# A change to a kernel

A Trainium2 kernel in Tile. Each change is traced through the code before it is run; then its result is given, and at the end why.

## The inputs

From the reference program:

~~~python
D_MODEL = 1024
BATCH = 1
SEQ = 1024
DEPTH = 2
CTX_LEN = 256
GRID_W = 64
HEAD_DIM = 64
D_MIX = D_MODEL
D_LRU = D_MIX // 2
LRU_BLOCKS = D_LRU // HEAD_DIM
LRU_BLOCK = D_LRU // LRU_BLOCKS
LRU_CONV_W = 4
LRU_PAD = (2, 1)
LRU_C = 8.0
GA_HEADS = D_MIX // 4 // HEAD_DIM
GA_KV = GA_HEADS // 2
WA_HEADS = D_MIX // 4 // HEAD_DIM
WA_KV = WA_HEADS // 2
WINDOW = 128
Q_BLOCK = 128
D_FF = 2816
FFN_CONV_W = 3
FFN_PAD = (1, 1)
ROPE_BASE = 10000.0
EPS = 1e-6
NEG_INF = -1e30
ATTN_SCALE = HEAD_DIM ** -0.5
IN_SPLITS = (D_LRU, D_LRU, GA_HEADS * HEAD_DIM, GA_KV * HEAD_DIM, GA_KV * HEAD_DIM,
             WA_HEADS * HEAD_DIM, WA_KV * HEAD_DIM, WA_KV * HEAD_DIM)
D_IN = sum(IN_SPLITS)
kernel_name = "hymba_style_rglru_gqa_swa_convffn_dit"
_drawn_inputs = setup_inputs
def setup_inputs(seed: int = 0) -> dict:
    key = jax.random.key(seed)
    ks = jax.random.split(key, 26)
    f32 = jnp.float32
    def nrm(k, shape, s):
        return jax.random.normal(k, shape, f32) * s
    u = jax.random.uniform(ks[12], (DEPTH, 2, D_LRU), f32, 0.9, 0.999)
    a0 = u ** (1.0 / LRU_C)
    lam = jnp.log(a0) - jnp.log1p(-a0)
    return {
        "x": nrm(ks[0], (BATCH, SEQ, D_MODEL), 1.0),
        "c": nrm(ks[1], (BATCH, D_MODEL), 1.0),
        "ctx": nrm(ks[2], (BATCH, CTX_LEN, D_MODEL), 1.0),
        "c_ctx": nrm(ks[3], (D_MODEL,), 1.0),
        "w_mod": nrm(ks[4], (DEPTH, D_MODEL, 6 * D_MODEL), 0.5 * D_MODEL ** -0.5),
        "b_mod": nrm(ks[5], (DEPTH, 6 * D_MODEL), 0.02),
        "norm1_g": 1.0 + nrm(ks[6], (DEPTH, D_MODEL), 0.05),
        "w_in": nrm(ks[7], (DEPTH, D_MODEL, D_IN), D_MODEL ** -0.5),
        "lru_conv_w": nrm(ks[8], (DEPTH, LRU_CONV_W, D_LRU), LRU_CONV_W ** -0.5),
        "lru_conv_b": nrm(ks[9], (DEPTH, D_LRU), 0.01),
        "lru_w_a": nrm(ks[10], (DEPTH, 2, LRU_BLOCKS, LRU_BLOCK, LRU_BLOCK), LRU_BLOCK ** -0.5),
        "lru_b_a": nrm(ks[11], (DEPTH, 2, D_LRU), 0.01),
        "lru_w_x": nrm(ks[13], (DEPTH, 2, LRU_BLOCKS, LRU_BLOCK, LRU_BLOCK), LRU_BLOCK ** -0.5),
        "lru_b_x": nrm(ks[14], (DEPTH, 2, D_LRU), 0.01),
        "lru_lam": lam,
        "ga_q_norm_g": 1.0 + nrm(ks[15], (DEPTH, HEAD_DIM), 0.05),
        "ga_k_norm_g": 1.0 + nrm(ks[16], (DEPTH, HEAD_DIM), 0.05),
        "wa_sink": nrm(ks[17], (DEPTH, WA_HEADS), 0.5),
        "w_out": nrm(ks[18], (DEPTH, D_MIX, D_MODEL), D_MIX ** -0.5),
        "norm2_g": 1.0 + nrm(ks[19], (DEPTH, D_MODEL), 0.05),
        "w_up": nrm(ks[20], (DEPTH, D_MODEL, 2 * D_FF), D_MODEL ** -0.5),
        "ffn_conv_w": nrm(ks[21], (DEPTH, FFN_CONV_W, 2 * D_FF), FFN_CONV_W ** -0.5),
        "ffn_conv_b": nrm(ks[22], (DEPTH, 2 * D_FF), 0.01),
        "w_down": nrm(ks[23], (DEPTH, D_FF, D_MODEL), D_FF ** -0.5),
        "final_norm_g": 1.0 + nrm(ks[24], (D_MODEL,), 0.05),
    }
def setup_inputs(seed=0):
    import zlib
    import numpy as np
    out = dict(_drawn_inputs(seed))
    spreads = {}
    factors = {'lru_b_a': 45.345,
     'lru_b_x': 24.375,
     'ga_q_norm_g': 8.0,
     'ga_k_norm_g': 8.0,
     'wa_sink': 64.0,
     'norm2_g': 3.007,
     'ffn_conv_b': 8.0}
    for name, (base, spread) in spreads.items():
        noise = np.random.default_rng([zlib.crc32(name.encode()), seed]).standard_normal(out[name].shape)
        drawn = base * np.exp(spread * noise) if base else spread * noise
        out[name] = jnp.asarray(drawn.astype(out[name].dtype))
    for name, factor in factors.items():
        out[name] = (out[name] * factor).astype(out[name].dtype)
    return out
~~~

## The kernel

This version passes the check below. Parts that the changes do not touch are left out, as marked.

~~~python
import math
from contextlib import ExitStack
import numpy as np
import concourse.bass as bass
import concourse.tile as tile
from concourse import mybir
F32 = mybir.dt.float32
F32R = mybir.dt.float32r
BF16 = mybir.dt.bfloat16
AF = mybir.ActivationFunctionType
OP = mybir.AluOpType
AX = mybir.AxisListType
P = 128
D = 1024
KT = D // P
SEQ = 1024
CTX = 256
TOK = SEQ + CTX
DEPTH = 2
HD = 64
DFF = 2816
NH = DFF // P
EPS = 1e-6
CHUNKS = {"c": (0, CTX), "A": (CTX, 512), "B": (CTX + 512, 512), "B0": (CTX + 512, 256), "B1": (CTX + 768, 256)}
PAD = 1288
PC, PL = 2, 260
NROW = 116
O_N1, O_N2, O_CW, O_CB, O_BA, O_BX, O_LAM, O_BM, O_FG = 0, 8, 16, 32, 36, 44, 52, 60, 108
SB0 = 16640
SB_END = 229368
class Region:
    def __init__(self, b, base, size):
        self.b, self.base, self.size, self.at = b, base, size, 0
    def take(self, name, shape, dtype=F32):
        t = self.b.sb(name, shape, dtype, self.base + self.at)
        n = int(np.prod(shape[1:])) * (2 if dtype == BF16 else 4)
# ... lines 37 to 42 stand in the diff
        self.n = 0
        self.ps_i = {}
    def sb(self, name, shape, dtype, off):
        self.n += 1
        return self.nc.alloc_sbuf_tensor_at(f"{name}_{self.n}", list(shape), dtype, offset=off).ap()
    def bank(self, ring):
        i = self.ps_i.get(ring, 0)
        self.ps_i[ring] = i + 1
        return self.banks[ring[i % len(ring)]]
    def act(self, out, in_, func=AF.Copy, **kw):
        return self.nc.scalar.activation(out, in_, func, **kw)
    def mm(self, out, lhsT, rhs, start, stop):
        return self.nc.tensor.matmul(out, lhsT, rhs, start=start, stop=stop)
    def tr(self, out, in_, n=P):
        return self.nc.tensor.transpose(out, in_, self.ident[:n, :n])
    def stt(self, out, in0, scalar, in1, op0, op1, eng=None):
        return (eng or self.nc.vector).scalar_tensor_tensor(out, in0, scalar, in1, op0=op0, op1=op1)
    def split(self, hi, lo, src, pool_lo=False):
        self.act(hi, src)
        if pool_lo:
            self.nc.gpsimd.tensor_tensor(lo, src, hi.bitcast(F32), op=OP.subtract)
        else:
            self.nc.vector.tensor_sub(lo, src, hi.bitcast(F32))
    def gemm(self, out, terms):
        n = len(terms) * 3
        i = 0
        for (wh, wl), (xh, xl) in terms:
            for a, b in ((wh, xh), (wh, xl), (wl, xh)):
                self.mm(out, a, b, i == 0, i == n - 1)
                i += 1
    def layout(self):
        at = SB0
        def reg(size):
            nonlocal at
            r = Region(self, at, size)
            at += size
# ... lines 79 to 90 stand in the diff
        if off is None:
            off = self.W0 + (self.w_i % 6) * 4096
            self.w_i += 1
        return self.sb("w", [P, 1024], F32R, off)
    def rawslot(self):
        t = self.sb("raw", [P, 1024], F32, self.R0 + (self.r_i % 2) * 4096)
        self.r_i += 1
        return t
    def weight(self, src, kk, n, offs=(None, None), pool_lo=True):
        raw = self.rawslot()
        self.nc.sync.dma_start(raw.rearrange("p (k n) -> p k n", k=kk), src)
        hi, lo = self.wslot(offs[0]), self.wslot(offs[1])
        self.split(hi, lo, raw, pool_lo=pool_lo)
        return hi.rearrange("p (k n) -> p k n", k=kk), lo.rearrange("p (k n) -> p k n", k=kk)
    def xtile(self, k, ch):
        if ch == "c":
            t = self.sb("ac", [P, 2, CTX], F32R, self.A0 + (32 + k) * 2048)
            return t[:, 0], t[:, 1]
        i = (0 if ch == "A" else 16) + 2 * k
        return tuple(self.sb("a", [P, 512], F32R, self.A0 + (i + j) * 2048) for j in range(2))
    def xlo(self, k, ch):
        if ch == "c":
            return self.A0 + (32 + k) * 2048 + 1024
        return self.A0 + ((0 if ch == "A" else 16) + 2 * k + 1) * 2048
    def new_x(self, chunks):
        return {ch: [self.xtile(k, ch) for k in range(KT)] for ch in chunks}
    def constants(self):
        nc, io, rc = self.nc, self.io, self.rc
        cst = self.sb("cst", [P, 516 + 128], F32, self.X0)
        nc.sync.dma_start(cst, io["cst"])
        self.ident = rc.take("ident", [P, P])
        nc.vector.tensor_copy(self.ident, cst[:, 0:128])
        self.identb = rc.take("identb", [P, P], BF16)
        nc.vector.tensor_copy(self.identb, cst[:, 0:128])
        self.masks = rc.take("masks", [P, 4, P], BF16)
        nc.vector.tensor_copy(self.masks.rearrange("p a b -> p (a b)"), cst[:, 128:640])
        self.bm = rc.take("bm", [P, 4])
        nc.vector.tensor_copy(self.bm, cst[:, 640:644])
        self.ones = rc.take("ones", [P, 1])
        nc.vector.memset(self.ones, 1.0)
        self.ones32 = rc.take("ones32", [P, 32])
        nc.vector.memset(self.ones32, 1.0)
        self.epsc = rc.take("epsc", [P, 1])
        nc.vector.memset(self.epsc, EPS)
        self.rope_at = rc.base + rc.at
        rc.take("rope", [P, 8, 2, HD])
        self.pcol = [rc.take("pcol", [P, NROW]) for _ in range(DEPTH)]
        self.fcol = [rc.take("fcol", [P, 4, 44]) for _ in range(DEPTH)]
        self.mod = [rc.take("mod", [P, 6, 2, KT]) for _ in range(DEPTH)]
        self.gs = [rc.take("gs", [P, 2, 2, KT]) for _ in range(DEPTH)]
        self.cond = rc.take("cond", [P, KT, 32])
        self.lcol = rc.take("lcol", [P, DEPTH, 4, 8])
        self.qkg = [rc.take("qkg", [P, 2, HD]) for _ in range(DEPTH)]
        self.sink = [rc.take("sink", [P, 4]) for _ in range(DEPTH)]
        self.small = [rc.take("small", [P, 60]) for _ in range(4)]
        self.mt = [rc.take("mt", [P, 32]) for _ in range(3)]
    def load_x(self, ch):
        nc, io = self.nc, self.io
        c0, n = CHUNKS[ch]
# ... lines 150 to 165 left out
    def htiles(self):
        return [self.sb("h", [P, TOK], F32, self.H0 + k * 5120) for k in range(KT)]
# ... lines 168 to 171 left out
    def params_early(self):
        nc, io = self.nc, self.io
# ... lines 174 to 176 left out
        ps = self.bank((6,))
# ... lines 178 to 180 left out
    def params_load(self, l, o):
        nc, io = self.nc, self.io
        ra = self.sb("ra", [NROW, P], F32, o)
        rows = [(io["norm1_g"][l], O_N1, 8), (io["norm2_g"][l], O_N2, 8),
# ... lines 185 to 203 left out
        ps = self.bank((4,))
        self.tr(ps[:, :NROW], ra, NROW)
        self.act(self.pcol[l], ps[:, :NROW])
        ps = self.bank((5,))
# ... lines 208 to 235 left out
    def mod_step(self, l, step, raw=None):
        nc = self.nc
        j, k = divmod(step, KT)
        if raw is None:
            raw = self.rawslot()
# ... lines 241 to 251 left out
        ps = self.bank((6,))
# ... lines 253 to 264 left out
    def mod_rows(self, l, js, width, bufs):
        nc = self.nc
        pc = self.pcol[l]
        todo, raws = [], {}
        for j in js:
            cs = range(2 if j < 2 or l < DEPTH - 1 else 1)
            w = width // len(cs)
            todo += [(j, cs, w, c0, k) for c0 in range(0, D, w) for k in range(KT)]
        def load(i):
            if i >= len(todo):
                return
            j, cs, w, c0, k = todo[i]
            raws[i] = self.sb("mraw", [P, w], F32, bufs[i % len(bufs)])
            nc.sync.dma_start(raws[i], self.io["w_mod"][l][k * P:(k + 1) * P, j * D + c0:j * D + c0 + w])
        for i in range(len(bufs)):
            load(i)
        for i, (j, cs, w, c0, k) in enumerate(todo):
            yield
            raw = raws.pop(i)
            if k == 0:
                acc = [self.sb("macc", [P, w], F32, self.rope_at + 4 * w * c) for c in cs]
            for c in cs:
                col = self.cond[:, k, c:c + 1]
                if k == 0:
                    nc.vector.tensor_scalar(acc[c], raw, col, None, op0=OP.mult)
                else:
                    self.stt(acc[c], raw, col, acc[c], OP.mult, OP.add)
            load(i + len(bufs))
            if k < KT - 1:
                continue
            yield
            yield
            ng = w // P
            ps = self.bank((7,))
            for c in cs:
                for g in range(4):
                    o = (g % ng) * P
                    nc.tensor.matmul(ps[32 * g:32 * g + 32, c * P:(c + 1) * P], self.ones32,
                                     acc[c][:, o:o + P], start=True, stop=True, tile_position=(0, 32 * g))
            s = self.sb("ms", [P, 256], F32, self.rope_at)[:, :P * len(cs)]
            nc.vector.tensor_copy(s, ps[:, :P * len(cs)])
            yield
            ps = self.bank((7,))
            n0 = c0 // P
            for c in cs:
                self.tr(ps[:, c * P:(c + 1) * P], s[:, c * P:(c + 1) * P])
            for c in cs:
                v = ps[:, c * P:(c + 1) * P].rearrange("p (g r) -> p r g", g=4)[:, 0, :ng]
                m = self.mod[l][:, j, c, n0:n0 + ng]
                nc.vector.tensor_tensor(m, v, pc[:, O_BM + 8 * j + n0:O_BM + 8 * j + n0 + ng], op=OP.add)
                if j in (1, 4):
                    q = (O_N1 if j == 1 else O_N2) + n0
                    self.stt(self.gs[l][:, j // 4, c, n0:n0 + ng], m, 1.0, pc[:, q:q + ng], OP.add, OP.mult)
    def mod_fill(self):
        for s in (*range(16, 32), *range(40, 48)):
            self.mod_step(0, s, self.sb("mraw", [P, 1024], F32, self.X0 + 35872) if s < 32 else None)
            yield
    def rstd_from(self, out, v, t):
# ... lines 323 to 325 left out
        nc.vector.tensor_tensor(t, out, out, op=OP.mult)
        nc.vector.tensor_tensor(t, t, v, op=OP.mult)
        nc.vector.tensor_scalar(t, t, -0.5, 1.5, op0=OP.mult, op1=OP.add)
        nc.vector.tensor_tensor(out, out, t, op=OP.mult)
    def stats_add(self, ch, k):
        nc = self.nc
        c0, n = CHUNKS[ch]
        src = self.h[k][:, c0:c0 + n]
        if k < 2:
            acc = self.sb("acc", [P, n], F32, self.T0 + 2048 * k)
# ... lines 336 to 342 stand in the diff
            else:
                nc.vector.tensor_add(self.acc[0], self.acc[0], sq)
            if k == 6:
                nc.vector.tensor_add(self.acc[0], self.acc[0], self.acc[1])
    def stats_fin(self, ch):
        nc = self.nc
        n = CHUNKS[ch][1]
        nb = n // P
        ps = self.bank((6,))
        for b in range(nb):
            self.mm(ps[:, b:b + 1], self.acc[0][:, b * P:(b + 1) * P], self.ones, True, True)
        s = self.small[{"A": 0, "B": 1, "c": 2, "B0": 1, "B1": 2}[ch]]
        v, y, t = s[:, 0:nb], s[:, 8:8 + nb], s[:, 16:16 + nb]
# ... lines 356 to 368 stand in the diff
            self.stt(t, self.h[k][:, c0:c0 + n], self.gs[l][:, w, c, k:k + 1], bc[:, :n], OP.mult, OP.mult)
            hi, lo = x[k]
            if k in (2, 5):
                self.act(t, t, AF.Identity, bias=sh)
                self.act(hi, t)
                nc.gpsimd.tensor_tensor(lo, t, hi.bitcast(F32), op=OP.subtract)
                continue
            self.act(hi, t, AF.Identity, bias=sh)
            self.stt(lo, t, sh, hi.bitcast(F32), OP.add, OP.subtract)
    def stats(self, ch):
        for k in range(KT):
            self.stats_add(ch, k)
        return self.stats_fin(ch)
    def norm(self, l, w, ch, x):
        self.norm_apply(l, w, ch, x, self.stats(ch))
    def load_bd(self, l):
# ... lines 385 to 387 left out
        for a, name in ((0, "lru_w_a"), (1, "lru_w_x")):
            for o in range(2):
                for d in range(2):
                    src = self.io[name][l, d].rearrange("(t o) c e -> o c t e", o=2)[o]
                    nc.sync.dma_start(bd[64 * o:64 * o + 64, a, d, :, 64 * o:64 * o + 64], src)
        self.bd = bd
    def proj(self, l, i, ch, x, w, ring):
        n = CHUNKS[ch][1]
        ps = self.bank(ring)
        self.gemm(ps[:, :n], [((w[0][:, k], w[1][:, k]), x[ch][k]) for k in range(KT)])
        return i, ch, ps[:, :n]
    def lru_evac(self, l, i, ch, ps):
        ct, gate = divmod(i, 2)
        c0, n = CHUNKS[ch]
        if not gate:
            r = self.lru_raw(ct)
            p0 = PC if ch == "c" else PL + c0 - CTX
            self.act(r[:, p0:p0 + n], ps)
        else:
            self.act(self.lru_gate(ct)[:, c0:c0 + n], ps, AF.Gelu_apprx_tanh)
    def lslot(self, i, w=TOK):
        return self.sb("lru", [P, w], F32, self.X0 + i * 5120 + (32 if i else 0))
    def lru_raw(self, ct):
        if ct not in self.raws:
            r = self.raws[ct] = self.lslot(0, PAD)
            for a, b in ((0, 2), (258, 260), (1284, 1286)):
                self.nc.gpsimd.memset(r[:, a:b], 0.0)
        return self.raws[ct]
# ... lines 416 to 419 left out
    def lru_conv(self, l, ct):
        pc = self.pcol[l]
        r = self.raws[ct]
        u = self.lslot(1)
        cw = lambda i: pc[:, O_CW + 4 * i + ct:O_CW + 4 * i + ct + 1]
        for p0, c0, n in ((PC, 0, CTX), (PL, CTX, SEQ)):
            self.act(u[:, c0:c0 + n], r[:, p0:p0 + n], AF.Identity, bias=pc[:, O_CB + ct:O_CB + ct + 1],
                     scale=cw(2))
# ... lines 428 to 430 left out
    def lru(self, l, ct, u):
# ... lines 432 to 434 left out
        for d in range(2):
            j = 4 * d + ct
            A, B, C = (self.lslot(3 + (self.lru_i + q) % 4) for q in range(3))
# ... lines 438 to 462 left out
        c0 = 0 if l < DEPTH - 1 else CTX
# ... lines 464 to 468 left out
    def lru_weight(self, l, i, pool_lo=True):
# ... lines 470 to 474 left out
    def in_proj(self, l, x, wc, fillers):
        nc, io = self.nc, self.io
        need = l < DEPTH - 1
        win = io["w_in"][l].rearrange("(k p) n -> p k n", p=P)
        self.raws, self.gates, self.ya, self.lru_i = {}, {}, {}, 0
# ... lines 480 to 486 left out
        def load(grp):
            ex = {1: (self.X0, self.X0 + 35872), 3: (self.X0 + 10240, self.X0 + 14336)}
            wp[grp] = [self.weight(win[:, 4 * q:4 * q + 4, 1024 + 256 * grp:1280 + 256 * grp], 4, 256,
                                   ex[grp] if q and grp in ex else (None, None), pool_lo=grp != 1)
                       for q in range(2)]
        done = set()
        for ct in range(4):
            for i in (2 * ct, 2 * ct + 1):
# ... lines 495 to 498 left out
                for ch in ("A", "B", "c"):
                    if ch == "c" and i % 2 and not need:
                        continue
                    for i2 in ((0, 1, 2) if (i, ch) == (0, "A") else (i,)):
                        if (i2, ch) not in done:
                            done.add((i2, ch))
                            ps = self.proj(l, i2, ch, x, wc[i2], (i2,) if (i, ch) == (0, "A") else (3, 0, 1, 2))
                            if (ct, i2) == (0, 2):
                                late = ps
# ... lines 508 to 524 left out
        self.gk, self.gv = hs(6, [P, 10, P]), hs(7, [P, 10, P])
        for grp in range(4):
# ... lines 527 to 530 left out
            for tt in range(10):
# ... lines 532 to 537 left out
                for k in range(KT):
                    ah, al = (z[:, o:o + P] for z in x[ch][k])
                    wh, wl = (z[:, k % 4] for z in wp[grp][k // 4])
# ... lines 541 to 558 left out
        for _ in fillers:
            pass
    def rms_heads(self, l):
# ... lines 562 to 568 left out
        for i, (x, nh, o, n) in enumerate(sets):
            m = n * nh
            sq = self.sb("sq", [P, 512], F32, self.RT + 2048 * (i % self.RN))
# ... lines 572 to 590 left out
    def apply_rope(self, xs, nh):
        nc = self.nc
        i = 0
        for x, t, n in xs:
# ... lines 595 to 598 left out
            bc = lambda z, w: z.unsqueeze(2).to_broadcast([P, n, nh, w])
# ... lines 600 to 630 left out
        return self.sb("t2", [P, 512], dtype, self.TT + 2048 * (self.t2_i % 2))
    def prologue(self, l, kind, g, q, ctxq, unit):
# ... lines 633 to 641 left out
        for b in range(2):
            tt = b if ctxq else 2 + 2 * q + b
# ... lines 644 to 647 left out
        ps = self.bank((6, 7))
# ... lines 649 to 657 left out
        mt = self.mt[i]
        nkb = 1 if ctxq else 3 if not win else 2
        for h in range(2):
            for b in range(2):
# ... lines 662 to 666 left out
                else:
                    j = 2 * q + b
                    lo, hi = max(j - 1, 0), min(j + 1, 7)
# ... lines 670 to 696 left out
        ps = self.bank((6, 7))
# ... lines 698 to 702 left out
    def main(self, l, kind, g, q, ctxq, unit, mix, tick):
# ... lines 704 to 719 left out
        late = []
# ... lines 721 to 754 left out
        for _ in self.pend:
            pass
        self.pend = self.finish(kind, g, q, ctxq, O, late, mix)
    def finish(self, kind, g, q, ctxq, O, late, mix):
# ... lines 759 to 773 left out
        ch, o = ("c", 0) if ctxq else ("A", q * 256) if q < 2 else ("B", (q - 2) * 256)
        hi, lo = mix[ch][k]
# ... lines 776 to 790 left out
        self.units = []
# ... lines 792 to 802 left out
    def prep_all(self, l):
        for un in self.units:
# ... lines 805 to 809 left out
            unit = {"kv": self.kvs[idx]}
# ... lines 811 to 814 left out
    def attention(self, l, mix):
        units = self.units
        self.RT, self.RN = self.A0 + 30 * 2048, 2
        side = iter(())
        steps = 9
        def tick(left):
            i = self.cur
            next(side, None)
            if self.ready >= min(i + 3, len(units)):
                return
            need = (i + 2 - self.ready) * steps - self.done
            if i + 2 < len(units) and units[i + 1][:2] != units[i][:2]:
                need += 4
            for _ in range(max(2, -(-need // (left + 1)))):
                if self.ready >= min(i + 3, len(units)):
                    return
                r = self.ready
                with self.tc.high_priority(200):
                    next(self.preps, None)
                self.done = 0 if self.ready > r else self.done + 1
        self.done = 0
        for i, un in enumerate(units):
            self.cur = i
            while self.ready <= i:
                next(self.preps)
                self.done = 0
            self.main(l, *un, self.state[i], mix, tick)
            if i < 4:
                self.mix_lru(l, i, mix)
            if i == 4:
                side = self.load_window(l)
            if i == len(units) // 2 - 3:
                for _ in side:
                    pass
        for _ in self.pend:
            pass
    def mix_lru(self, l, ct, mix):
        for ch in mix:
            c0, n = CHUNKS[ch]
            hi, lo = mix[ch][ct]
            self.split(hi, lo, self.ya[ct][:, c0:c0 + n])
    def load_window(self, l):
# ... lines 857 to 864 left out
        nc.sync.dma_start(self.wq[0][:, q0:], self.wsp[0, q0:5].rearrange("t p n -> p t n"))
        nc.sync.dma_start(self.wq[1], self.wsp[0, 5:].rearrange("t p n -> p t n"))
        yield
        for w in ((self.wk[:, 2:6], 2, 4), (self.wk[:, 6:10], 6, 4)):
            self.apply_rope([w], 2)
            yield
        for t, n in ((2, 2), (4, 1), (5, 2), (7, 2), (9, 1)):
            self.apply_rope([(self.wq[t // 5][:, t % 5:t % 5 + n], t, n)], 4)
            yield
    def out_proj(self, l, mix, chunks):
# ... lines 875 to 880 stand in the diff
        def one(n, ch, w):
            c0, m = CHUNKS[ch]
            ps = self.bank((0, 1, 2, 3))[:, :m]
# ... lines 884 to 894 stand in the diff
                next(rows, None)
# ... lines 896 to 1003 stand in the diff
        t0 = c0 // P - 2
        fg = self.pcol[0]
        hg = []
        for k in range(KT):
            self.stats_add(ch, k)
            t = self.sb("hg", [P, 512], F32, self.A0 + 2048 * (k + (0 if ch == "A" else 8)) + (1024 if ch == "B1" else 0))
            t = t[:, :n]
            self.act(t, self.h[k][:, c0:c0 + n], AF.Copy, scale=fg[:, O_FG + k:O_FG + k + 1])
            hg.append(t)
        out = [self.sb("ot", [P, D], F32, self.A0 + 2048 * (16 + 2 * (t0 + b))) for b in range(n // P)]
        for half in range(2):
            for b in range(n // P):
                ps = self.bank((4, 5, 7))
                for q in range(4):
                    self.tr(ps[:, q * P:(q + 1) * P], hg[4 * half + q][:, b * P:(b + 1) * P])
                self.act(out[b][:, half * 512:half * 512 + 512], ps)
        y = self.stats_fin(ch)
        for b in range(n // P):
            o = out[b]
            nc.vector.tensor_scalar(o, o, y[:, b:b + 1], None, op0=OP.mult)
            r0 = c0 - CTX + b * P
            nc.sync.dma_start(self.io["out"][0, r0:r0 + P, :], o)
    def build(self, ctx):
        tc, nc, io = self.tc, self.nc, self.io
        pp = ctx.enter_context(tc.tile_pool(name="ps", bufs=1, space=bass.MemoryType.PSUM))
# ... lines 1029 to 1041 stand in the diff
        for k in range(KT):
            self.stats_add("A", k)
        loads = self.params_load(0, self.X0 + 4608)
        for s in range(16):
            next(loads, None)
            next(loads, None)
            if s == 7:
                for _ in loads:
                    pass
            self.mod_step(0, s, self.sb("mraw", [P, 1024], F32, self.X0 + 8704 + 4096 * (s % 5)))
            if s == 8:
                y = self.stats_fin("A")
            if s == 7:
                self.lru_cols(0)
        first = self.first_weights(0)
        x = self.new_x(("A", "B", "c"))
        self.norm_apply(0, 0, "A", x["A"], y)
        self.load_x("B")
        self.norm(0, 0, "B", x["B"])
        self.load_x("c")
        self.norm(0, 0, "c", x["c"])
        self.load_rope()
        for l in range(DEPTH):
            need = l < DEPTH - 1
            chunks = ("A", "B", "c") if need else ("A", "B")
            if l:
                first = self.first_weights(l)
# ... lines 1069 to 1079 stand in the diff
                self.load_rope()
            else:
                last(lambda ch: self.final(ch))
def host_constants():
    cst = np.zeros((P, 644), np.float32)
    cst[:, :128] = np.eye(P, dtype=np.float32)
    r, c = np.meshgrid(np.arange(P), np.arange(P), indexing="ij")
    neg = np.float32(-1e30)
    cst[:, 128:256] = np.where(c > r, neg, np.float32(0))
    cst[:, 256:512] = neg
# ... lines 1090 to 1093 left out
    t = np.arange(SEQ)
# ... lines 1095 to 1099 left out
_INS = ["x", "c", "ctx", "c_ctx", "w_mod", "b_mod", "norm1_g", "w_in", "lru_conv_w", "lru_conv_b", "lru_w_a",
        "lru_b_a", "lru_w_x", "lru_b_x", "lru_lam", "ga_q_norm_g", "ga_k_norm_g", "wa_sink", "w_out", "norm2_g",
        "w_up", "ffn_conv_w", "ffn_conv_b", "w_down", "final_norm_g"]
def kernel(**inputs):
# ... lines 1104 to 1106 left out
    arrays, io = {}, {}
    for name, a in [(n, inputs[n]) for n in _INS] + list(host_constants().items()):
        a = np.ascontiguousarray(a)
        arrays[f"in_{name}"] = a
        io[name] = nc.dram_tensor(f"in_{name}", a.shape, mybir.dt.from_np(a.dtype), kind="ExternalInput").ap()
    io["out"] = nc.dram_tensor("out_0", (1, SEQ, D), F32, kind="ExternalOutput").ap()
    with tile.TileContext(nc) as tc, ExitStack() as ctx:
        Builder(tc, io).build(ctx)
    r = run_bass_kernel_spmd(nc, [arrays], core_ids=[0])
    return r.results[0]["out_0"]
~~~

## The check

Each version is built for the chip and then run in the instruction-level simulator with its race detector on. The run must end, and the outputs must be finite and agree with the reference within bounds. A version can fail by a data race, a semaphore race, a deadlock, NaN or inf, wrong values, a read of memory that it has not written, or a refusal by the build. The simulator fills memory that was never written with NaN and refuses most reads of bytes that still belong to an earlier tile. Tile gives a tile its slot at its first write; tiles of one tag take their slots in the order in which the code first writes them, while other ready work may be reordered; a deadlock over slots is found when the kernel is built.

## Change 1, to the kernel above

~~~diff
--- before.py
+++ after.py
@@ -37,6 +37,216 @@
         self.at += (n + 31) // 32 * 32
         assert self.at <= self.size, (name, self.at, self.size)
         return t
+class UpProj:
+    RING = (0, 1, 2, 3, 4, 5, 6)
+    def __init__(self, b, l, chunks):
+        self.b, self.l = b, l
+        self.cs = "c" in chunks
+        S = lambda i: b.A0 + 16384 * i
+        two = lambda i: [(S(i) + 4096 * k, S(i) + 4096 * k + 2048) for k in range(4)]
+        at = {"11": two(0), "21": two(1), "t3": two(2), "t2": two(3), "22": two(7),
+              "t1": [(S(6) + 2048 * k, S(5) + 2048 * k) for k in range(4)],
+              "t4": [(S(6) + 8192 + 2048 * k, S(5) + 8192 + 2048 * k) for k in range(4)]}
+        self.x = {n: [tuple(b.sb("x" + n, [P, 512], F32R, o) for o in os) for os in v] for n, v in at.items()}
+        self.f = {n: [b.sb("x" + n, [P, 512], F32, os[1]) for os in v] for n, v in at.items()}
+        self.xc = [b.xtile(k, "c") for k in range(KT)]
+        self.units = [b.W0 + 4096 * (i - 4) for i in range(10)]
+        if not self.cs:
+            self.units += [S(4) + 4096 * i for i in range(4)]
+        self.u = 4
+        self.w = {}
+        self.wup = b.io["w_up"][l].rearrange("(k p) n -> p k n", p=P)
+        b.ps_i.pop(self.RING, None)
+        o = S(8)
+        self.fr = [b.sb("fr", [P, PAD], F32, o + 5152 * j) for j in range(2)]
+        self.cv = [b.sb("cv", [P, PAD], F32, o + 5152 * (2 + j)) for j in range(2)]
+        self.p1 = [b.sb("p1", [P, 512], F32, o + 5152 * 4 + 2048 * j) for j in range(2)]
+    def norm(self, ch):
+        b, nc, l = self.b, self.b.nc, self.l
+        ahead = self.ahead() if ch == "B" else iter(())
+        for k in range(KT):
+            b.stats_add(ch, k)
+        next(ahead, None)
+        y = b.stats_fin(ch)
+        next(ahead, None)
+        if ch == "c":
+            return b.norm_apply(l, 1, ch, self.xc, y)
+        c0, n = CHUNKS[ch]
+        bc = b.rstd_rows(ch, y)
+        for _ in ahead:
+            pass
+        sh = lambda k: b.mod[l][:, 3, 0, k:k + 1]
+        def scaled(t, k):
+            b.stt(t, b.h[k][:, c0:c0 + n], b.gs[l][:, 1, 0, k:k + 1], bc, OP.mult, OP.mult)
+        def both(name, k, t, s):
+            hi, lo = self.x[name][k]
+            b.act(hi, t, AF.Identity, bias=s)
+            b.stt(lo, t, s, hi.bitcast(F32), OP.add, OP.subtract)
+        f = self.f
+        if ch == "A":
+            for k in range(KT):
+                t = f["t1"][k] if k < 4 else f["t4"][k - 4]
+                scaled(t, k)
+                both("11" if k < 4 else "21", k % 4, t, sh(k))
+            return
+        d = b.mt[2][:, 16:20]
+        nc.vector.tensor_tensor(d, b.mod[l][:, 3, 0, 4:8], b.mod[l][:, 3, 0, 0:4], op=OP.subtract)
+        for k in range(4):
+            t1, t2, t3, t4, x2 = (f[q][k] for q in ("t1", "t2", "t3", "t4", "22"))
+            scaled(t3, k)
+            nc.vector.tensor_tensor(t1, t3, t1, op=OP.subtract)
+            scaled(x2, k + 4)
+            b.stt(t2, x2, sh(k + 4), t1, OP.add, OP.subtract)
+            b.stt(t3, x2, d[:, k:k + 1], t3, OP.add, OP.subtract)
+            b.stt(t4, t4, sh(k + 4), t2, OP.add, OP.subtract)
+            both("22", k, x2, sh(k + 4))
+            for t in ("t2", "t3", "t4", "t1"):
+                hi, lo = self.x[t][k]
+                b.split(hi, lo, f[t][k], pool_lo=t in ("t1", "t4"))
+    def unit(self):
+        o = self.units[self.u % len(self.units)]
+        self.u += 1
+        return o
+    def load(self, j, z, k0, k1, o):
+        t = z * NH + j
+        raw = self.b.sb("wr", [P, k1 - k0, P], F32, o)
+        self.b.nc.sync.dma_start(raw, self.wup[:, k0:k1, t * P:(t + 1) * P])
+        return raw
+    def pair(self, k, o, oh):
+        return [self.b.sb("w", [P, k, P], F32R, q) for q in (oh, o)]
+    def plain(self, j, z):
+        k0 = 0 if z == 0 or self.cs else 4
+        o = self.unit()
+        oh = self.unit() if k0 == 0 else o + 2048
+        raw = self.load(j, z, k0, 8, o)
+        hi, lo = self.pair(8 - k0, o, oh)
+        self.b.split(hi, lo, raw, pool_lo=True)
+        for k in range(k0 // 4, 2):
+            q = 4 * k - k0
+            self.w[j, "gv"[z] + str(k + 1)] = hi[:, q:q + 4], lo[:, q:q + 4]
+    def sums_g(self, j):
+        o = self.unit()
+        self.sg = self.load(j, 0, 0, 8, o), o, self.unit()
+    def sums_v(self, j):
+        b, nc = self.b, self.b.nc
+        o = self.unit()
+        v, oh = self.load(j, 1, 0, 8, o), self.unit()
+        g, og, ogh = self.sg
+        tt = lambda e, out, x, y, op: e.tensor_tensor(out, x, y, op=op)
+        tt(nc.vector, v[:, 4:], v[:, :4], v[:, 4:], OP.add)
+        tt(nc.gpsimd, v[:, :4], g[:, :4], v[:, :4], OP.subtract)
+        tt(nc.vector, g[:, :4], v[:, 4:], g[:, :4], OP.subtract)
+        tt(nc.gpsimd, g[:, 4:], g[:, 4:], g[:, :4], OP.subtract)
+        for raw, r, h, names in ((g, og, ogh, ("s2", "s4")), (v, o, oh, ("s3", "s1"))):
+            hi, lo = self.pair(8, r, h)
+            b.split(hi, lo, raw, pool_lo=True)
+            for q, n in enumerate(names):
+                self.w[j, n] = hi[:, 4 * q:4 * q + 4], lo[:, 4 * q:4 * q + 4]
+    def mm(self, j, w, x):
+        ps = self.b.bank(self.RING)
+        wh, wl = self.w[j, w]
+        self.b.gemm(ps, [((wh[:, k], wl[:, k]), self.x[x][k]) for k in range(4)])
+        return ps
+    def context(self, j, z):
+        if not self.cs:
+            return
+        ps = self.b.bank(self.RING)[:, :256]
+        i = 0
+        for q in range(2):
+            wh, wl = self.w[j, "gv"[z] + str(q + 1)]
+            for k in range(4):
+                xh, xl = self.xc[4 * q + k]
+                for a, c in ((wh, xh), (wh, xl), (wl, xh)):
+                    self.b.mm(ps, a[:, k], c, i == 0, i == 23)
+                    i += 1
+        self.b.act(self.fr[z][:, PC:PC + 256], ps)
+    def part(self, j, n):
+        b, nc = self.b, self.b.nc
+        gA, gB = (self.fr[0][:, PL + 512 * i:PL + 512 * i + 512] for i in range(2))
+        vA, vB = (self.fr[1][:, PL + 512 * i:PL + 512 * i + 512] for i in range(2))
+        u = self.p1[j % 2]
+        add = lambda out, x, y: nc.vector.tensor_tensor(out, x, y, op=OP.add)
+        w, x = {1: ("g1", "11"), 2: ("g2", "21"), 6: ("s2", "t2"), 3: ("s4", "22"), 7: ("s3", "t3"),
+                4: ("v2", "t4"), 5: ("s1", "t1")}[n]
+        ps = self.mm(j, w, x)
+        if n == 1:
+            b.act(u, ps)
+        elif n == 2:
+            add(gA, ps, u)
+        elif n == 6:
+            add(u, ps, u)
+        elif n == 3:
+            add(gB, ps, u)
+        elif n == 7:
+            add(vB, ps, u)
+        elif n == 4:
+            add(vA, ps, vB)
+        else:
+            add(gB, ps, gB)
+            add(vB, ps, vB)
+    def ahead(self):
+        for p in ((0, 1), (1, 1), (0, 2), (1, 2)):
+            self.part(*p)
+            yield
+        for p in ((0, 0), (1, 0), (0, 1)):
+            self.context(*p)
+    def early(self):
+        self.plain(0, 0)
+        self.plain(0, 1)
+        self.plain(1, 0)
+    def conv(self, j, z):
+        b, fc = self.b, self.b.fcol[self.l]
+        a0, a1 = (PC if self.cs else PL), PL + SEQ
+        t = z * NH + j
+        c, r = self.cv[z], self.fr[z]
+        b.act(c[:, a0:a1], r[:, a0:a1], AF.Identity, scale=fc[:, 1, t:t + 1], bias=fc[:, 3, t:t + 1])
+        b.stt(c[:, a0:a1], r[:, a0 - 1:a1 - 1], fc[:, 0, t:t + 1], c[:, a0:a1], OP.mult, OP.add)
+        b.stt(c[:, a0:a1], r[:, a0 + 1:a1 + 1], fc[:, 2, t:t + 1], c[:, a0:a1], OP.mult, OP.add)
+        if z == 0:
+            return b.act(c[:, a0:a1], c[:, a0:a1], AF.Silu)
+        g = self.cv[0]
+        b.nc.vector.tensor_mul(g[:, a0:a1], g[:, a0:a1], c[:, a0:a1])
+        b.nc.sync.dma_start(b.ysp[j][:, a0 - PC:a1 - PC], g[:, a0:a1])
+    def run(self, fillers):
+        b = self.b
+        for r in self.fr:
+            for p, q in ((0, 2), (258, 260), (1284, 1286)):
+                b.nc.gpsimd.memset(r[:, p:q], 0.0)
+        def fill(n):
+            for _ in range(n):
+                next(fillers, None)
+        for j in range(NH):
+            if j == 0:
+                self.sums_g(0)
+                self.sums_v(0)
+            else:
+                if j > 1:
+                    self.part(j, 1)
+                self.plain(j, 1)
+                if j < NH - 1:
+                    self.plain(j + 1, 0)
+                if j > 1:
+                    self.context(j, 0)
+                    self.part(j, 2)
+            if j < NH - 1:
+                self.sums_g(j + 1)
+            fill(2)
+            self.part(j, 6)
+            self.part(j, 3)
+            if 0 < j < NH - 1:
+                self.sums_v(j + 1)
+            fill(2)
+            self.part(j, 7)
+            self.part(j, 4)
+            if j == 0:
+                self.sums_v(1)
+            else:
+                self.context(j, 1)
+            fill(2)
+            self.part(j, 5)
+            fill(2)
+            self.conv(j, 0)
+            self.conv(j, 1)
 class Builder:
     def __init__(self, tc, io):
         self.tc, self.nc, self.io = tc, tc.nc, io
@@ -79,12 +289,11 @@
             return r
         self.rc = reg(15840)
         self.A0 = at; at += 40 * 2048
+        self.X0 = at; at += 8 * 5152
+        self.R0 = at; at += 2 * 4096
         self.H0 = at; at += 8 * 5120
         self.W0 = at; at += 6 * 4096
-        self.R0 = at; at += 2 * 4096
-        self.X0 = at
-        self.XS = SB_END - at
-        assert self.XS >= 8 * 5152, self.XS
+        assert at <= SB_END, at
         self.w_i = 0
         self.r_i = 0
     def wslot(self, off=None):
@@ -336,7 +545,7 @@
             self.act(acc, src, AF.Square)
             self.acc = [acc] if k == 0 else self.acc + [acc]
         else:
-            sq = self.sb("sq", [P, n], F32, self.T0 + 2048 * (2 + k % 3))
+            sq = self.sb("sq", [P, n], F32, self.T0 + 2048 * (2 + k % self.TN))
             self.act(sq, src, AF.Square)
             if k in (3, 5):
                 nc.gpsimd.tensor_tensor(self.acc[1], self.acc[1], sq, op=OP.add)
@@ -356,13 +565,17 @@
         nc.vector.tensor_scalar(v, ps[:, :nb], 1.0 / D, EPS, op0=OP.mult, op1=OP.add)
         self.rstd_from(y, v, t)
         return y
-    def norm_apply(self, l, w, ch, x, y):
-        nc = self.nc
-        c0, n = CHUNKS[ch]
-        c = 1 if ch == "c" else 0
+    def rstd_rows(self, ch, y):
+        n = CHUNKS[ch][1]
         bc = self.bank((4, 5))
         for b in range(n // P):
             self.tr(bc[:, b * P:(b + 1) * P], y[:, b:b + 1].to_broadcast([P, P]))
+        return bc
+    def norm_apply(self, l, w, ch, x, y):
+        nc = self.nc
+        c0, n = CHUNKS[ch]
+        c = 1 if ch == "c" else 0
+        bc = self.rstd_rows(ch, y)
         for k in range(KT):
             t = self.sb("nt", [P, n], F32, self.xlo(k, ch))
             sh = self.mod[l][:, 3 * w, c, k:k + 1]
@@ -875,6 +1088,7 @@
         nc, io = self.nc, self.io
         wout = io["w_out"][l].rearrange("(k p) n -> p k n", p=P)
         c0 = 0 if "c" in chunks else CTX
+        chunks = [ch for ch in ("c", "A", "B") if ch in chunks]
         self.h = self.htiles()
         for k in range(KT):
             nc.sync.dma_start(self.h[k][:, c0:], self.hsp[k][:, c0:])
@@ -884,11 +1098,13 @@
             self.gemm(ps, [((w[0][:, k], w[1][:, k]), mix[ch][k]) for k in range(KT)])
             hv = self.h[n][:, c0:c0 + m]
             self.stt(hv, ps, self.mod[l][:, 2, 1 if ch == "c" else 0, n:n + 1], hv, OP.mult, OP.add)
+        def spill(n):
+            nc.sync.dma_start(self.hsp[n][:, c0:], self.h[n][:, c0:])
         rows = iter(())
         for n in range(5):
             w = self.weight(wout[:, :, n * P:(n + 1) * P], 8, P, pool_lo=n > 1)
             if n == 0 and l == 0:
-                rows = self.mod_rows(l, (4,), 1024, [self.MS0] + [self.X0 + 24576 + 2048 * q for q in range(3)])
+                rows = self.mod_rows(l, (4,), 1024, [self.MS0] + [self.X0 + 2048 * q for q in range(3)])
             for ch in chunks:
                 one(n, ch, w)
                 next(rows, None)
@@ -896,108 +1112,89 @@
         for _ in rows:
             pass
         ws = [self.weight(wout[:, :, n * P:(n + 1) * P], 8, P,
-                          tuple(self.X0 + 4096 * (2 * (n - 5) + j) for j in range(2))) for n in range(5, 8)]
-        x = self.new_x(chunks)
+                          tuple(self.X0 + 16384 + 4096 * (2 * (n - 5) + j) for j in range(2))) for n in range(5, 8)]
+        for n in range(5):
+            spill(n)
+        up = UpProj(self, l, chunks)
+        self.T0, self.TN = self.X0 + 40960, 2
         for ch in chunks:
             for n in range(5, 8):
                 one(n, ch, ws[n - 5])
-            self.norm(l, 1, ch, x[ch])
-        return x
-    def ffn(self, l, x, chunks, fillers):
+            if ch == "A":
+                up.early()
+            up.norm(ch)
+        for n in range(5, 8):
+            spill(n)
+        self.T0, self.TN = self.X0 + 30944, 3
+        return up
+    def down_proj(self, l, chunks):
         nc, io = self.nc, self.io
         cs = "c" in chunks
-        wup = io["w_up"][l].rearrange("(k p) n -> p k n", p=P)
-        wdn = io["w_down"][l]
-        fc = self.fcol[l]
-        X = self.X0
-        raws = [self.sb("fr", [P, PAD], F32, X + (4 + j) * 5152) for j in range(2)]
-        for r in raws:
-            for a, b in ((0, 2), (258, 260), (1284, 1286)):
-                nc.gpsimd.memset(r[:, a:b], 0.0)
-        a0 = PC if cs else PL
-        a1 = PL + SEQ
-        order = ("A", "B", "c") if cs else ("A", "B")
-        ys, cv = {}, {}
-        def fetch(j, z):
-            if z < 2:
-                t = z * NH + j
-                return self.weight(wup[:, :, t * P:(t + 1) * P], 8, P)
-            raw = self.rawslot()
-            nc.sync.dma_start(raw, wdn[j * P:(j + 1) * P, :])
-            hi, lo = self.wslot(), self.wslot()
-            self.split(hi, lo, raw, pool_lo=True)
-            return hi, lo
-        stages = [(j, z) for j in range(NH) for z in (0, 1)]
-        for j in range(NH - 3):
-            stages.insert(3 * j + 4, (j, 2))
-        stages += [(j, 2) for j in range(NH - 3, NH)]
-        got = {}
-        def weights(j, z):
-            i = stages.index((j, z))
-            for s in stages[i:i + 2]:
-                if s not in got:
-                    got[s] = fetch(*s)
-            return got[j, z]
-        def up(j, z):
-            wh, wl = weights(j, z)
-            for ch in order:
-                c0, n = CHUNKS[ch]
-                ps = self.bank((0, 1, 2, 3))[:, :n]
-                self.gemm(ps, [((wh[:, k], wl[:, k]), x[ch][k]) for k in range(KT)])
-                p0 = PC if ch == "c" else PL + c0 - CTX
-                self.act(raws[z][:, p0:p0 + n], ps)
-        def conv(j, z):
-            t = z * NH + j
-            c = self.sb("cv", [P, PAD], F32, X + (6 + z) * 5152)
-            r = raws[z]
-            self.act(c[:, a0:a1], r[:, a0:a1], AF.Identity, scale=fc[:, 1, t:t + 1], bias=fc[:, 3, t:t + 1])
-            self.stt(c[:, a0:a1], r[:, a0 - 1:a1 - 1], fc[:, 0, t:t + 1], c[:, a0:a1], OP.mult, OP.add)
-            self.stt(c[:, a0:a1], r[:, a0 + 1:a1 + 1], fc[:, 2, t:t + 1], c[:, a0:a1], OP.mult, OP.add)
-            cv[j, z] = c[:, a0:a1]
-            if z == 0:
-                self.act(cv[j, 0], cv[j, 0], AF.Silu)
-                return
-            g = cv[j, 0]
-            nc.vector.tensor_mul(g, g, cv[j, 1])
-            yo = X + 2 * (j % 2) * 5152 if j < NH - 1 else self.A0 + 32 * 2048
-            yh, yl = (self.sb("y", [P, PAD], F32R, yo + q * 5152) for q in range(2))
-            self.split(yh[:, a0:a1], yl[:, a0:a1], g)
-            ys[j] = (yh, yl)
-        def add(ps, n, ch):
-            c0, m = CHUNKS[ch]
-            hv = self.h[n][:, c0:c0 + m]
-            self.stt(hv, ps, self.mod[l][:, 5, 1 if ch == "c" else 0, n:n + 1], hv, OP.mult, OP.add)
+        a0, a1 = (PC if cs else PL), PL + SEQ
+        A, X = self.A0, self.X0
+        wspots = (A + 49152, A + 57344, X + 20608, X + 28800, X + 36992, self.W0)
+        ys, ws = {}, {}
+        def fetch(j):
+            o = X + 10304 * (j - 20) if j >= 20 else A + 10304 * (j % 4)
+            yh, yl = (self.sb("y", [P, PAD], F32R, o + 5152 * q) for q in range(2))
+            raw = self.sb("yr", [P, PAD], F32, o + 5152)
+            nc.sync.dma_start(raw[:, a0:a1], self.ysp[j][:, a0 - PC:a1 - PC])
+            o = A + 65536 + 8192 * (j - 20) if j >= 20 else wspots[j % 6]
+            wh, wl = (self.sb("w", [P, D], F32R, o + 4096 * q) for q in range(2))
+            wr = self.sb("wr", [P, D], F32, o + 4096)
+            nc.sync.dma_start(wr, io["w_down"][l][j * P:(j + 1) * P, :])
+            self.split(wh, wl, wr, pool_lo=True)
+            self.split(yh[:, a0:a1], yl[:, a0:a1], raw[:, a0:a1])
+            ys[j], ws[j] = (yh, yl), (wh, wl)
         def term(j, n, ch):
             c0, m = CHUNKS[ch]
             p0 = PC if ch == "c" else PL + c0 - CTX
-            hi, lo = got[j, 2]
-            yh, yl = ys[j]
-            return (hi[:, n * P:(n + 1) * P], lo[:, n * P:(n + 1) * P]), (yh[:, p0:p0 + m], yl[:, p0:p0 + m])
-        def down(js, parts, ring, after=None):
-            for j in js:
-                weights(j, 2)
+            (wh, wl), (yh, yl) = ws[j], ys[j]
+            return (wh[:, n * P:(n + 1) * P], wl[:, n * P:(n + 1) * P]), (yh[:, p0:p0 + m], yl[:, p0:p0 + m])
+        def acc(n, ch):
+            if ch == "c":
+                o = X + 16384 + 1024 * n if n < 4 else A + 41216 + 1024 * (n - 4)
+            else:
+                o = (A + 65536 if ch == "A" else X) + 2048 * n
+            return self.sb("da", [P, CHUNKS[ch][1]], F32, o)
+        def group(js, parts, ring, evac):
             for ch in parts:
+                c0, m = CHUNKS[ch]
+                g = self.mod[l][:, 5, 1 if ch == "c" else 0]
                 for n in range(KT):
-                    ps = self.bank(ring[ch] if after else ring)[:, :CHUNKS[ch][1]]
+                    ps = self.bank(ring[ch] if isinstance(ring, dict) else ring)[:, :m]
                     self.gemm(ps, [term(j, n, ch) for j in js])
-                    add(ps, n, ch)
-                    if n in (1, 4, 7):
-                        next(fillers, None)
-                if after is not None:
-                    after(ch)
-        for j in range(NH):
-            up(j, 0)
-            conv(j, 0)
-            up(j, 1)
-            if j == NH - 1:
-                conv(j, 1)
-            if 0 < j < NH - 2:
-                down((j - 1,), order, (4, 5, 6))
-            if j < NH - 1:
-                conv(j, 1)
-        down((NH - 3,), order, (0, 1, 2, 3, 4, 5))
-        ring = {ch: (3, 7) if ch == "c" else (0, 1, 2, 3, 7) for ch in CHUNKS}
-        return lambda after: down((NH - 2, NH - 1), order if cs else ("A", "B0", "B1"), ring, after)
+                    evac(n, ch, ps, g[:, n:n + 1], self.h[n][:, c0:c0 + m])
+                yield ch
+        def first(n, ch, ps, g, hv):
+            self.act(acc(n, ch), ps, AF.Copy, scale=g)
+        def add(n, ch, ps, g, hv):
+            self.stt(hv, ps, g, hv, OP.mult, OP.add)
+        order = ("A", "B", "c") if cs else ("A", "B")
+        fetch(0)
+        fetch(1)
+        self.h = self.htiles()
+        for q in range(0, NH - 2, 2):
+            fetch(q + 2)
+            fetch(q + 3)
+            if q == 0:
+                for ch in order:
+                    c0, m = CHUNKS[ch]
+                    for k in range(KT):
+                        nc.sync.dma_start(self.h[k][:, c0:c0 + m], self.hsp[k][:, c0:c0 + m])
+            for ch in group((q, q + 1), order, (0, 1, 2, 3, 4, 5, 6), first if q == 0 else add):
+                if q:
+                    continue
+                c0, m = CHUNKS[ch]
+                for n in range(KT):
+                    hv = self.h[n][:, c0:c0 + m]
+                    eng = nc.vector if ch == "A" else nc.gpsimd
+                    eng.tensor_tensor(hv, hv, acc(n, ch), op=OP.add)
+        def last(after):
+            ring = {ch: (3, 7) if ch == "c" else (0, 1, 2, 3, 7) for ch in CHUNKS}
+            for ch in group((NH - 2, NH - 1), order if cs else ("A", "B0", "B1"), ring, add):
+                after(ch)
+        return last
     def final(self, ch):
         nc = self.nc
         c0, n = CHUNKS[ch]
@@ -1029,13 +1226,14 @@
         self.banks = [pp.tile([P, 512], F32, name=f"bank{i}", tag=f"bank{i}") for i in range(8)]
         self.hsp = nc.dram_tensor("h_spill", [KT, P, TOK], F32).ap()
         self.wsp = nc.dram_tensor("w_spill", [2, 10, P, 256], F32).ap()
+        self.ysp = nc.dram_tensor("y_spill", [NH, P, PL + SEQ - PC], F32).ap()
         self.layout()
         self.constants()
         self.mr = [self.rc.take("mr", [P, 4, 2], F32R) for _ in range(3)]
         self.MS0 = self.rc.base + self.rc.at
         self.rc.at += 2048
         assert self.rc.at <= self.rc.size, self.rc.at
-        self.T0 = self.X0 + 30944
+        self.T0, self.TN = self.X0 + 30944, 3
         self.params_early()
         self.h = self.htiles()
         self.load_x("A")
@@ -1069,11 +1267,12 @@
             self.in_proj(l, x, first, self.mod_fill() if l == 0 else iter(()))
             mix = self.new_x(chunks)
             self.attention(l, mix)
-            x = self.out_proj(l, mix, chunks)
+            up = self.out_proj(l, mix, chunks)
             fill = self.mod_rows(l + 1, range(6), 512, (self.MS0, self.rope_at + 2048)) if need else iter(())
-            last = self.ffn(l, x, chunks, fill)
+            up.run(fill)
             for _ in fill:
                 pass
+            last = self.down_proj(l, chunks)
             if need:
                 x = self.new_x(("A", "B", "c"))
                 last(lambda ch: self.norm(l + 1, 0, ch, x[ch]))
~~~

### Trace

1. Hunks in order.
- UpProj (new): Strassen-Winograd up projection. Operand pairs in A0 blocks S(0..7), weight units at W0-16384 onward, fr/cv/p1 at S(8), PSUM ring 0-6, DRAM ysp.
- layout: order becomes A0, X0, R0, H0, W0; S(5) = X0.
- stats_add: sq slot uses `k % self.TN`.
- rstd_rows split out of norm_apply.
- out_proj: chunk order c, A, B; spill(n) to hsp; mod_rows bufs at X0; ws at X0+16384; T0 = X0+40960, TN 2.
- ffn replaced by down_proj (fetch, acc, group).
- build: ysp, TN, up.run, down_proj.

2. Space. A0 = 16640+15840 = 32480; X0 = 114400; R0 = 155616; H0 = 163808; W0 = 204768; end 229344 <= 229368. The assert holds.

3. Addresses relative to A0: X0 81920, R0 123136, H0 131328, W0 172288. S(5) = 81920, S(6) = 98304, S(7) = 114688, S(8) = 131072.
- ws: X0+16384 to X0+40960 = 98304..122880, over the t1/t4 hi tiles (S(6)) and the first 8192 bytes of "22" (S(7)).
- T0 = 122880: acc0 122880, acc1 124928, sq 126976 and 129024..131072. These lie over R0 and the upper "22" tiles, ending at S(8).
- fr[0] starts at 131072, 256 bytes below H0; fr, cv, p1 end at 131072+20608+4096 = 155776. Unit 0 is W0-16384 = 155904. No overlap among them.
- All of these lie over h: h[0] 131328..136448, h[4] 151808..156928, h[5] 156928 onward.

4. Is h overwritten while still needed? `ahead()` runs inside norm("B"). part(0,1) writes p1[0] at 131072+20608 = 151680..153728, over h[3]'s tail (h[3] 146688..151808) and the first 1920 bytes of h[4]. The first `next(ahead)` comes after all stats_add for B. p1[1] is 153728..155776, i.e. h[4] bytes 1920..3968.
- Chunk B is tokens 768..1280, bytes 3072..5120 of each h tile.
- p1[0] covers h[3] bytes 4992..5120 (151680-146688 = 4992): tokens 1248..1280, inside chunk B.
- p1[1] covers h[4] bytes 1920..3968: tokens 480..992, of which 768..992 are chunk B.
This holds only if p1's offset is right, so recheck: `o + 5152 * 4 + 2048 * j` with o = S(8) = A0+131072. 5152*4 = 20608. The value stands.

5. Recheck H0. A0+81920 = X0; X0+41216 = 123136 = R0; R0+8192 = 131328 = H0. h[k] = H0+5120k: h[3] = 146688, h[4] = 151808. Step 4 stands: p1[0] begins 128 bytes before h[4].

6. Order in norm("B"):
- stats_add for k = 0..7 reads h[:, B].
- `next(ahead)`: part(0,1), `b.act(u, ps)` writes p1[0] = 151680..153728.
- stats_fin; `next(ahead)`: part(1,1) writes p1[1] = 153728..155776.
- rstd_rows; `for _ in ahead`: part(0,2) `add(gA, ps, u)` writes gA = fr[0][:, 260:772], bytes 131072+1040..+3088 = 132112..134160, h[0] bytes 784..2832: chunks c and A only. The offsets here appear chosen to avoid B. part(1,2) writes the same gA again.
- context writes fr[0][:, 2:258] = 131080..132104 (h[0] c part, plus below H0), and fr[1] at 136224+8.. = 136232..137256. h[1] starts at 136448; 136232..136448 is h[0] bytes 4904..5120, chunk B tokens 1226..1280.
- Then the loop: `scaled(t3, k)` reads `b.h[k][:, c0:c0 + n]` for k = 0..3 and `scaled(x2, k + 4)` for h[4..7].
So h[0][:, B], h[3][:, B] and h[4][:, B] are read in program order after fr[1], p1[0] and p1[1] wrote over parts of them. At k = 0 the first read `scaled(t3, 0)` meets bytes 136232..136448 written under the name fr (layer 0, cs true).

7. A second sign: part(1,2) overwrites gA of j=0 with j=1's gA, both in fr[0]. In run, j=0 does not recompute parts 1, 2, and j=1 skips them (`if j > 1`). conv(0,0) would then use gA of j=1, and context(1,0) overwrites context(0,0) in fr[0] as well. With a single fr pair this gives wrong values for j=0 even apart from step 6. The lines for fr are all printed, and no per-j index appears in gA, so this fault is certain, but met later.

8. How does step 6 show? These tensors come from `alloc_sbuf_tensor_at`, each under its own name at a fixed offset. Does anything order the p1 write against the later h read? Two readings: dependencies tracked by address keep program order, so the h read follows the write and returns bytes whose last writer is p1 or fr, another tensor; this is a read of memory holding another tile's data. If tracking went by name only, the passing kernel's `nt` over xlo and lslot reuse would race; they pass, so tracking is by address. The kernel does read across names nowhere obvious: split reads raw and writes lo at the same address under a new name, then reads lo by that name. The simulator is stated to refuse a read of bytes belonging to an earlier tile; here h is the older tensor reading bytes a newer one wrote, which falls in class G's wording. If that read is let through, the data are finite fp32 values and the result is wrong values.

9. Earlier places, before norm("B").
- norm("c"): xc at A0+65536.. is mix's c area; out_proj of c is finished for n = 5..7 before it. acc over R0: the raw slots were split already. Closed by order.
- norm("A"): writes f["t1"], f["t4"] at S(5), over the mod_rows bufs, drained by `for _ in rows`. "11" and "21" at S(0), S(1) cover mix A only (0..32768), already consumed. ws at S(6) untouched until B's matmuls are issued.
- early: units 4..9 = W0 slots; plain(0,0) 4,5; plain(0,1) 6,7; plain(1,0) 8,9. The n<5 weights are done. In-place gpsimd subtract into F32R lo reads raw and hi from SBUF, legal.
- UpProj takes fresh xtile names for c, written by norm_apply before context reads.

10. Later places, briefly.
- spill(5..7) reads h[5..7] at 156928 onward, before sums_g(0) takes units 0,1; spill(0..4) was issued before the overwrites, so hsp is intact.
- Strassen algebra: t1 unshifted difference, t2 = x22 - t1 with shift, consistent with the s-sums on a quick pass.
- `add(gA, ps, u)` has one PSUM input, allowed; the Trainium skill, PSUM — Partial Sum Buffer, limits VectorE to one.
- bc in bank 4 or 5: ring restarts at 0; parts take 0,1,2,3, contexts 4,5,6. rstd_rows runs after two parts, then contexts take banks 4 and 5 and overwrite bc before `scaled` reads it in layer 0: one more wrong-value fault, on the same bank tile, raising no refusal. Also `bc` is [P,512] while context writes only columns :256.
- ysp pad columns 256..257 come from cv over fr pads, written after the memsets.

11. Weighing. Three faults follow from `ahead()`: h[0], h[3], h[4] chunk-B bytes taken by fr[1], p1[0], p1[1]; bc clobbered; gA of j=0 lost. All are certain. The first met is `scaled(t3, 0)` reading h[0] bytes last written as fr[1], followed by h[4] under p1[1]. The forecast is a refused read of another tile's data; wrong values are the fallback if the simulator lets the read pass.

Verdict before the run: it reads memory that it has not written, or goes out of bounds (chance of passing: 3 in 100).

### Result

The version read memory that it had not written, or went out of bounds.

~~~text
RuntimeError: Attempt to read data for sbuf tensor h_905_5809 (id: 910) accessed memory that's potentially conflicting with
  - fr_1052_6446 (line 257, 
~~~

## Trying a fix

Step 6 found it: by allocation count `h_905` is `h[0]` and `fr_1052` is `fr[1]`, overlapping by 216 bytes; line 257 is the return in `sb`, and the message is cut. `ahead` must follow the B loop, for j=0 only; steps 7 and 10 need the same cure.

~~~diff
--- before.py
+++ after.py
@@ -64,16 +64,11 @@
     def norm(self, ch):
         b, nc, l = self.b, self.b.nc, self.l
-        ahead = self.ahead() if ch == "B" else iter(())
         for k in range(KT):
             b.stats_add(ch, k)
-        next(ahead, None)
         y = b.stats_fin(ch)
-        next(ahead, None)
         if ch == "c":
             return b.norm_apply(l, 1, ch, self.xc, y)
         c0, n = CHUNKS[ch]
         bc = b.rstd_rows(ch, y)
-        for _ in ahead:
-            pass
         sh = lambda k: b.mod[l][:, 3, 0, k:k + 1]
         def scaled(t, k):
@@ -104,4 +99,5 @@
                 hi, lo = self.x[t][k]
                 b.split(hi, lo, f[t][k], pool_lo=t in ("t1", "t4"))
+        self.ahead()
     def unit(self):
         o = self.units[self.u % len(self.units)]
@@ -186,9 +182,8 @@
             add(vB, ps, vB)
     def ahead(self):
-        for p in ((0, 1), (1, 1), (0, 2), (1, 2)):
-            self.part(*p)
-            yield
-        for p in ((0, 0), (1, 0), (0, 1)):
-            self.context(*p)
+        self.part(0, 1)
+        self.part(0, 2)
+        self.context(0, 0)
+        self.context(0, 1)
     def early(self):
         self.plain(0, 0)
@@ -221,6 +216,8 @@
                 self.sums_v(0)
             else:
-                if j > 1:
-                    self.part(j, 1)
+                self.part(j, 1)
+                if j == 1:
+                    self.context(1, 0)
+                    self.part(1, 2)
                 self.plain(j, 1)
                 if j < NH - 1:
~~~

Every read of `h[0]` to `h[4]` and of `bc` now precedes the `p1` and `fr` writes; `spill(5)` to `spill(7)` read above 155776. The j=1 gate parts run after `conv(0, 0)` and before `plain(1, 1)` retakes units 8 and 9, which hold their weights. No space is added. The Winograd sums and the other unit turns recount correctly. What remains is `down_proj`, not yet reached, and left-out users of the new layout. Chance of passing: 77 in 100.

The patched version read memory that it had not written, or went out of bounds.

~~~text
RuntimeError: Attempt to read data for sbuf tensor da_1565_11666 (id: 1570) accessed memory that's potentially conflicting with
  - da_1557_11632 (line 254, 
~~~

### A second try, on top of the first

The run shows the first fault gone: both layer-0 norms and `up.run` were passed, and another fault, which it hid, now shows in `down_proj`. Line 254 is again the return of `sb`; the message is cut there. `acc(n, ch)` allocates a new tensor `da` at each call. With `q == 0` and chunk A, `first` writes eight of them, n = 0 to 7. The loop after the group then calls `acc` afresh and reads what it returns. `da_1565` is eight allocations after `da_1557`: the same address for the same n, under a name nothing has written. The change's line `return self.sb("da", ...)` does it, for B and c too. The repair must give writer and reader one tensor per (n, ch), so `acc` keeps them in a dictionary; `f`, `x`, `raw` and `wr` are already made once and held.

~~~diff
--- before.py
+++ after.py
@@ -1149,10 +1149,14 @@
             (wh, wl), (yh, yl) = ws[j], ys[j]
             return (wh[:, n * P:(n + 1) * P], wl[:, n * P:(n + 1) * P]), (yh[:, p0:p0 + m], yl[:, p0:p0 + m])
+        accs = {}
         def acc(n, ch):
+            if (n, ch) in accs:
+                return accs[n, ch]
             if ch == "c":
                 o = X + 16384 + 1024 * n if n < 4 else A + 41216 + 1024 * (n - 4)
             else:
                 o = (A + 65536 if ch == "A" else X) + 2048 * n
-            return self.sb("da", [P, CHUNKS[ch][1]], F32, o)
+            accs[n, ch] = self.sb("da", [P, CHUNKS[ch][1]], F32, o)
+            return accs[n, ch]
         def group(js, parts, ring, evac):
             for ch in parts:
~~~

The add now reads the very tensor that `first` wrote, and the dictionary is local, so layer 1 gets its own. No address moves. The accumulators end at X0+16384 for B, X0+20480 for c and A0+81920 for A, clear of live `y` and weight slots; the slots of j = 20 and 21 are taken only at `q == 18`. The `j % 4` and `j % 6` turns recount clean. Layer 1 and `final` in the new layout are still unrun, as is the comparison of values. Chance of passing: 85 in 100.

The patched version passed the check.

The pass bears out both causes but does not test the `gA` and `bc` moves singly; the patched version was not run on a chip. Both are cured; `ahead` gives up its j=1 part and its early place. "overlapping by 216 bytes": the tensors share 224, `context` writes 216. "must follow": by the byte ranges only the evacuations into `p1[0]` and `fr[1]` must, and that of `part(0, 2)`, which reads `p1[0]`. "units 8 and 9": layer 0 only. "X0+20480 for c": for n < 4, else up to A0+45312.

## Why change 1 failed

The deciding rule comes from the messages: a read through one tensor of bytes that another tensor has taken is refused, as the simulator does with most such reads. Before the change these lines were safe because H0 held `h` alone while the FFN ran: `fr` and `cv` lay in X0, and no projection was issued inside the norm.

The second fault falls under the same rule from the other side. A fresh tensor made at a used address has no writer of its own, so what was written under another name may not, in most reads, be read through it; the reader here needs the tensor that was written. With one tensor for both, the add waits for that write and reads the tensor that was written. Before the change `add` put each PSUM result straight into `h`, without an accumulator tile in between.

By the code a chip would be harmed by the first fault too (not run): for 54 tokens the features held in h[0] would be taken from projection values.

The trace in hindsight. Step 6 decided it; its addresses and those of steps 2 to 5 recount correctly.

Step 8 is false in "read across names nowhere obvious": in `down_proj`, `acc(n, ch)` makes a new `da` tensor per call. The trace missed this later fault, and the run of the first try met it.

Step 8 inferred address tracking from the passing kernel. The message settles its doubt: here an older tensor reading a newer tensor's bytes is refused. Step 10 checked the algebra only "on a quick pass"; the patched version keeps it and passes the comparison of values. The faults of steps 7 and 10 (`gA`, `bc`) hold by the code; no run showed either alone.

To carry over. When work is pulled ahead into an earlier phase and its outputs sit at fixed offsets over a live tensor, compute the byte ranges of each early write against every read of that tensor still to come, and check the PSUM banks it takes against those still held. Where a helper places a tensor at each call, check that writer and reader hold the same one.
